# A change to a kernel

A Trainium2 kernel in raw Bass. Each change is traced through the code before it is run; then its result is given, and at the end why.

## The inputs

From the reference program:

~~~python
D_MODEL = 1024
BATCH = 1
SEQ = 256
DEPTH = 2
HEAD_DIM = 64
ROPE_THETA = 10000.0
RET_HEADS = 4
RET_DK = 64
RET_DV = 64
RET_CHUNK = 128
SWA_Q_HEADS = 6
SWA_KV_HEADS = 2
SWA_WINDOW = 128
SWA_BLOCK = 128
MLA_HEADS = 6
MLA_Q_RANK = 384
MLA_KV_RANK = 256
MLA_NOPE = 64
MLA_ROPE = 32
MLA_V = 64
MLA_BLOCK = 128
RET_W = RET_HEADS * RET_DV
SWA_W = SWA_Q_HEADS * HEAD_DIM
MLA_W = MLA_HEADS * MLA_V
D_MIX = RET_W + SWA_W + MLA_W
IN_SIZES = (
    RET_HEADS * RET_DK,
    RET_HEADS * RET_DK,
    RET_W,
    RET_W,
    SWA_Q_HEADS * HEAD_DIM,
    SWA_KV_HEADS * HEAD_DIM,
    SWA_KV_HEADS * HEAD_DIM,
    MLA_Q_RANK,
    MLA_KV_RANK,
    MLA_ROPE,
)
IN_COLS = sum(IN_SIZES)
N_EXPERTS = 16
N_GROUPS = 4
EXPERTS_PER_GROUP = N_EXPERTS // N_GROUPS
TOP_K = 2
D_EXPERT = 256
DEEPNORM_ALPHA = (2 * DEPTH) ** 0.25
DEEPNORM_BETA = (8 * DEPTH) ** -0.25
LN_EPS = 1e-5
RMS_EPS = 1e-6
NEG_INF = -1e30
N_HEADS = 8
N_KV_HEADS = 2
GQA_GROUP = N_HEADS // N_KV_HEADS
def setup_inputs(seed=0):
    out = dict(first_inputs(seed))
    for name, value in second_inputs(seed + 1).items():
        if name != "x":
            out[name + "_2"] = value
    return out
def setup_inputs(seed=0):
    import zlib
    import numpy as np
    out = dict(_drawn_inputs(seed))
    spreads = {}
    factors = {'ret_gn_w': 8.0,
     'swa_sinks': 8.0,
     'mla_q_norm_w': 5.607,
     'mla_kv_norm_w': 5.541,
     'b_gate_2': 8.0,
     'attn_sink_2': 23.925}
    for name, (base, spread) in spreads.items():
        noise = np.random.default_rng([zlib.crc32(name.encode()), seed]).standard_normal(out[name].shape)
        drawn = base * np.exp(spread * noise) if base else spread * noise
        out[name] = __import__('jax').numpy.asarray(drawn.astype(out[name].dtype))
    for name, factor in factors.items():
        out[name] = (out[name] * factor).astype(out[name].dtype)
    return out
~~~

## The kernel

This version passes the check below. Parts that the changes do not touch are left out, as marked.

~~~python
# ... lines 1 to 3 stand in the diff
from contextlib import ExitStack
F32 = mybir.dt.float32
F32R = mybir.dt.float32r
I32 = mybir.dt.int32
ACT = mybir.ActivationFunctionType
ALU = mybir.AluOpType
AX = mybir.AxisListType
P = 128
T = 256
NC = T // P
D = 1024
DK = D // P
DEPTH = 2
ALPHA = (2 * DEPTH) ** 0.25
LN_EPS, RMS_EPS, NEG = 1e-5, 1e-6, -1e30
# ... lines 19 to 29 left out
AQ, AK, AV, PP, GA, GB, IN2 = 0, 512, 640, 768, 1280, 2304, 3328
AH, AG = 8, 2
NU2 = 2816 // FE
# ... lines 33 to 38 stand in the diff
S1_UQ, S1_UKV, S1_RQ, S1_OUT = 6, 8, 10, 14
S1 = S1_OUT + 4
# ... lines 41 to 60 left out
NS = NU2 - 2
A21, A11, A12, A22, S1_OF_A, S2_OF_A, S3_OF_A, S4_OF_A = range(8)
# ... lines 63 to 65 left out
S2_Q = 3 * NU2
# ... lines 67 to 70 left out
S2 = S2_FFN2 + 3 * NU2
# ... lines 72 to 117 left out
CONSTANTS, COMMON, PER_BLOCK = _constants()
# ... lines 119 to 142 left out
    def __init__(self, sem, per_layer, first=0):
        self.sem, self.per_layer, self.first = sem, per_layer, first
    def after(self, l, n):
        return l * self.per_layer + (n + self.first)
def program(nc, a, out):
    ctx = ExitStack()
    with ctx:
        def sb(name, shape, dt=F32):
            return ctx.enter_context(nc.sbuf_tensor("sb_" + name, shape, dt))
# ... lines 152 to 160 left out
        op_hi = sb("op_hi", [P, DK, T], F32R)
        op_lo = sb("op_lo", [P, DK, T], F32R)
# ... lines 163 to 165 left out
        const = sb("const", [P, COMMON])
        per_block = sb("per_block", [P, PER_BLOCK])
        table = sb("table", [P, 2, D])
# ... lines 169 to 194 left out
        with ExitStack() as fast:
            t_raw = fast.enter_context(nc.sbuf_tensor("sb_t_raw", [P, 4, 512], F32))
            a_parts = fast.enter_context(nc.sbuf_tensor("sb_a_parts", [P, 8, P], F32))
            mix_a_hi, mix_a_lo = (fast.enter_context(nc.sbuf_tensor(f"sb_{name}", [P, 7, P], F32R)) for name in ("mix_a_hi", "mix_a_lo"))
            joint = fast.enter_context(nc.sbuf_tensor("sb_joint", [P, 3, 512], F32))
# ... lines 200 to 220 left out
        ident = c("ident")
# ... lines 222 to 270 left out
        es, dsink = take(16), take(16)
# ... lines 272 to 277 stand in the diff
        biased = take(32).rearrange("p (c e) -> p c e", c=NC)
# ... lines 279 to 286 left out
        bank = [ctx.enter_context(nc.psum_tensor(f"bank{i}", [P, 512], F32)) for i in range(8)]
        TPB = 4
# ... lines 289 to 291 left out
        def by_quarter(ch, h, k):
            return bank[(6, 7, 0, 1)[2 * h + k // 2]][:, (k % 2) * P:(k % 2) * P + P]
        def ybank(ch, n):
            return bank[2 * ch + n]
# ... lines 296 to 307 left out
        part_hi, part_lo = signal("part_hi"), signal("part_lo")
        first_ss, first_rstd = signal("first_ss"), signal("first_rstd")
        moe_in = [signal(f"moe_in{i}", 32 * moe_uses(i)) for i in range(0, MOE_RING + MOE_FIRST, 2)]
        F = {}
        for name, n, first in (
# ... lines 313 to 319 left out
            ("mix_c0", 2, 0), ("ln_var", 4, 0), ("ln_rstd", 4, 0), ("ln1", 4, 0), ("table", 64, 0),
            ("sums_out", 4, 0), ("xT_a", 4, 0), ("logit", 8, 0), ("logit_out", 2, 0), ("folded", 2, 0), ("logits", 1, 0), ("routed", 1, 0),
            ("hot", 1, 0), ("counted", 1, 0), ("ranked", 1, 0), ("sized", 1, 0), ("in_slot", 2, 0), ("xs_hi", 4, 0), ("xs_lo0", 2, 0), ("xs_lo", 2, 0),
            ("gathered", 2 * DK, 0), ("xg_a", 4, 0), ("xg_d", 12, 0), ("gates", 1, 0), ("slot", PAIRS, 0), ("of_slot", PAIRS, 0),
# ... lines 324 to 329 stand in the diff
        for name, n, first in (
            ("x_ready", 12, 2), ("cur", 1, 0), ("opT", 16, 0), ("op_hi", 16, 0), ("op_lo", 16, 0),
# ... lines 332 to 334 left out
            ("probs", 2, 0), ("br_c0", 2, 0), ("z", 4, 0), ("br_out", 1, 0), ("out_c0", 2, 0),
# ... lines 336 to 342 stand in the diff
        final_scaled, final_a, final_d = signal("final_scaled"), signal("final_a"), signal("final_d")
# ... lines 344 to 347 left out
        def split_hi(act, raw_count, number, slot, first=HALF, second=HALF, parts=(0, 1)):
# ... lines 349 to 355 left out
        def split_lo(dve, number, slot, first=HALF, second=HALF, parts=(0, 1), on=nc.vector):
# ... lines 357 to 365 left out
        def moe_done(engine, l, s, layers_ago=0):
            done = F["done_b" if s % 2 else "done_a"]
# ... lines 368 to 443 left out
                    sp.wait_ge(F["x_ready"].sem, F["x_ready"].after(l, 0))
                    sp.dma_start(table[:, i, :], a[name][bass.ds(l, 1), :].to_broadcast([P, D])).then_inc(F["table"].sem, 16)
# ... lines 446 to 461 left out
                    sp.wait_ge(F["ln1"].sem, F["ln1"].after(l, 4))
                    sp.dma_start(table[:, i, :], a[name][bass.ds(l, 1), :].to_broadcast([P, D])).then_inc(F["table"].sem, 16)
# ... lines 464 to 510 left out
                sp.wait_ge(G["x_ready"].sem, G["x_ready"].after(l, 0))
# ... lines 512 to 551 left out
                pool.sem_inc(F["x_ready"].sem, 1)
# ... lines 553 to 578 left out
                pool.wait_ge(F["proj"].sem, F["proj"].after(l, 6))
# ... lines 580 to 599 left out
                pool.wait_ge(F["proj"].sem, F["proj"].after(l, 8))
# ... lines 601 to 620 left out
                    pool.wait_ge(F["ln_var"].sem, F["ln_var"].after(l, n + 1))
                    nc.gpsimd.tensor_tensor(lrstd[:, n % 2:n % 2 + 1], lve[:, n % 2:n % 2 + 1], half[:, 0:1], ALU.pow).then_inc(F["ln_rstd"].sem, 1)
# ... lines 623 to 626 left out
                pool.wait_ge(F["x_ready"].sem, F["x_ready"].after(DEPTH, 2 * ch - 2))
                pool.sem_inc(G["x_ready"].sem, 1)
# ... lines 629 to 639 left out
                pool.wait_ge(G["proj"].sem, G["proj"].after(l, 4))
# ... lines 641 to 656 left out
        def _(pe):
            pe.wait_ge(ident_in.sem, 16)
            def wait(S, name, l, n):
                pe.wait_ge(S[name].sem, S[name].after(l, n))
# ... lines 661 to 687 left out
            def transposes_c(S, ch, ready, place=lambda ch, h, k: bank[TPB + 2 * ch + h][:, k * P:k * P + P], halves_of=range(2)):
                for h in halves_of:
                    ready(h)
                    for k in range(4):
                        o = (4 * h + k) * P
                        i = nc.tensor.transpose(place(ch, h, k), x[:, ch, o:o + P], ident)
                    i.then_inc(S["opT"].sem, 1)
# ... lines 695 to 700 stand in the diff
                        at = (slot + s) % RING
# ... lines 702 to 709 stand in the diff
                            before(0, 0)
                            for k in range(4):
                                i = nc.tensor.matmul(dst(0), op_lo[:, k, 0:P], tile(at, 512, 2, k, 0, 512)[0], start=False, stop=False)
# ... lines 713 to 766 left out
            def fast_down(slot, names, opening=False, closing=False):
                for name in names:
                    of_a, direct, of_b, b = FAST[name]
                    w = tile(slot, D, 1, direct[0], 512 * direct[1], 512) if direct else (t_hi[:, of_b, :], t_lo[:, of_b, :])
                    i = products(bank[b][:, :], mix_a_hi[:, of_a - 1, :], mix_a_lo[:, of_a - 1, :], *w, opening, closing)
                return i
# ... lines 773 to 775 left out
            by_chunk, by_half = ((0, 0), (0, 1), (1, 0), (1, 1)), ((0, 0), (1, 0), (0, 1), (1, 1))
            def units(S, l, base, per_layer, j0, count, n0, before, parts, between=None, paired=True):
                num = lambda j: slab_number(base, per_layer, l, j)
                run = n0 // NU2
                mixed, plain = ((1, 0), (0, 0), (0, 1), (1, 1)), ((0, 0), (1, 0), (0, 1), (1, 1))
                up_slot, down_slot = (j0 + 2) % RING, (j0 + 4) % RING
# ... lines 782 to 807 left out
                def fast_unit(u, first):
# ... lines 809 to 811 left out
                        fast_down(down_slot, (2, 3)).then_inc(S["direct_done"].sem, 1)
# ... lines 813 to 818 left out
                    fast_down(down_slot, (6, 7), first).then_inc(slab_done.sem, 1)
# ... lines 820 to 823 left out
                j = j0 + 3 * u - 1
# ... lines 825 to 837 stand in the diff
                    self.S, self.l, self.release, self.n = S, l, release, 0
# ... lines 839 to 844 left out
                def done(self, i):
# ... lines 846 to 855 left out
            for l in range(DEPTH):
                jobs = Jobs(F, l, RELEASE1)
                num = lambda j: slab_number(0, S1, l, j)
                def x_transposed(ch, halves_of=range(2)):
                    def ready(h):
                        if l > 0:
                            wait(F, "x_ready", l, 2 * ch + h - 3)
                        elif h == 0:
                            pe.wait_ge(x_in[ch].sem, 16)
                    transposes_c(F, ch, ready, halves_of=halves_of)
                def x_ready(*turns):
                    def before(ch, t):
# ... lines 868 to 870 left out
                        if t % 4 == 0:
                            wait(F, "op_lo", l, 2 * ch + t // 4 + 1)
                    return before
                def block1(b, j, before=None, halves=range(2), first_half=False):
                    n = BLOCKS1[b][1]
                    at = 2 * (b % 2)
# ... lines 877 to 891 stand in the diff
                nc.tensor.transpose(bank[7][:, 0:n], rows_of[:, :], ident[0:n, 0:n]).then_inc(F["cols"].sem, 1)
# ... lines 893 to 1028 left out
                        i.then_inc(F["opT"].sem, 1)
# ... lines 1030 to 1221 left out
                def general():
# ... lines 1223 to 1240 left out
                    pe.sem_inc(F["slot"].sem, PAIRS)
                    pe.sem_inc(F["y0_a"].sem, PAIRS)
                    pe.sem_inc(F["y0_b"].sem, PAIRS)
# ... lines 1244 to 1248 left out
            for l in range(DEPTH):
# ... lines 1250 to 1255 stand in the diff
                        pe.wait_ge(part_lo.sem, 2 * ch + t // 4 + 1)
                    if t % 4 == 2:
                        wait(G, "op_lo", l, 2 * ch + t // 4 + 1)
                def transposes_h(h, banks, part):
                    for n in (2 * h, 2 * h + 1):
                        for ch in range(NC):
                            if n == 2 * h:
                                wait(G, "x_ready", l, part + ch + 1)
# ... lines 1264 to 1266 left out
                        i.then_inc(G["opT"].sem, 1)
                def pairs_ready(n0, banks=None, part=None):
                    def before(ch, t):
                        if ch == 0 and t % 2 == 0:
                            wait(G, "op_lo", l, n0 + t // 2 + 1)
                        if banks is not None and ch == 1 and t == 0:
# ... lines 1273 to 1280 stand in the diff
                units(G, l, BASE2, S2, 0, NU2, 0, first_ready, by_half, lambda: transposes_h(0, TPB, 0))
# ... lines 1282 to 1362 left out
                        i.then_inc(G["opT"].sem, 1)
# ... lines 1364 to 1395 left out
        def _(act):
            def wait(S, name, l, n):
                act.wait_ge(S[name].sem, S[name].after(l, n))
# ... lines 1399 to 1403 left out
            def units_hi(S, l, base, per_layer, j0, count, n0, col, more=True, second=lambda: None):
                num = lambda j: slab_number(base, per_layer, l, j)
                ring = per_layer // RING
                def ahead(j_fixed, u, parts=(0, 1)):
                    split_hi(act, l * (16 * ring) + u * 16 + 16 * (base // RING + j_fixed // RING + 1),
                             l * per_layer + u * 3 + (base + j_fixed), j_fixed % RING, parts=parts)
                def silu(u, last_slab, chunks=range(NC), of=lambda ch: bank[HB + ch]):
                    for ch in chunks:
# ... lines 1412 to 1415 left out
                        nc.scalar.activation(sg[:, ch, :], of(ch)[:, 0:FE], ACT.Silu,
                                             scale=1.0 if col is None else col(ch)).then_inc(S["sg"].sem, 1)
                run = n0 // NU2
                slot = (j0 + 4) % RING
                def direct_hi(u):
                    for i, part in enumerate((slice(0, 512), slice(D, 2 * D))):
                        act.wait_ge(raw_in[slot][i].sem, l * (16 * ring) + u * 16 + 16 * (base // RING + (j0 + 4) // RING + 1))
                        last = nc.scalar.activation(whi[slot][:, part], raw[slot][:, part], ACT.Copy)
                    last.then_inc(S["direct_hi"].sem, 1)
                def last_hi_of(n, b):
                    wait(S, "aT", l, n)
                    nc.scalar.activation(last_hi.rearrange("p f t -> p (f t)"), b[:, :], ACT.Copy).then_inc(S["a_hi"].sem, 1)
                def t_part(part):
# ... lines 1429 to 1438 stand in the diff
                    nc.scalar.activation(a_parts[:, 0:4, :].rearrange("p i t -> p (i t)"), b[:, :], ACT.Copy).then_inc(S["a_in"].sem, 1)
                one = lambda ch: bank[HB]
                silu(0, num(j0 + 1), (0,))
                ahead(j0 + 3, 0)
                second()
                silu(0, num(j0 + 1), (1,), lambda ch: first_up_bank(n0, ch))
# ... lines 1445 to 1453 stand in the diff
                direct_hi(1)
                with act.Fori(2, count - 1) as u:
                    operands_hi(u - 1)
                    silu(u, num(u * 3 + j0), (0,), one)
                    wait(S, "direct_done", l, u + (run * NS - 1))
# ... lines 1459 to 1467 left out
                ahead(j0 + 2, u)
                silu(u, num(u * 3 + j0), (1,), one)
                last_hi_of(n0 + count, bank[HB])
# ... lines 1471 to 1476 stand in the diff
                    nc.scalar.activation(hi[:, 4 * h:4 * h + 4, ch * P:ch * P + P], bank[banks + 2 * ch + h][:, :].rearrange("p (k t) -> p k t", k=4),
                                         ACT.Copy).then_inc(S["op_hi"].sem, 1)
            for l in range(DEPTH):
# ... lines 1480 to 1487 left out
                        nc.scalar.activation(proj[:, ch, c0:c0 + n], bank[at + ch][:, 0:n], ACT.Copy).then_inc(F["proj"].sem, 1)
# ... lines 1489 to 1512 left out
                if l == 0:
                    act.wait_ge(slab_done.sem, 1)
                    act.wait_ge(raw_in[0][0].sem, 16)
                    for h, made in enumerate((first_hi, hi_made)):
                        tile_of = slice(512 * h, 512 * h + 512)
                        nc.scalar.activation(whi[0][:, tile_of], raw[0][:, tile_of], ACT.Copy).then_inc(made.sem, 1)
                        operand_hi_c(F, l, h, TPB, ((0, h),))
                    hi1(0, 0, (1,))
# ... lines 1521 to 1527 stand in the diff
                block_out(0, 0)
# ... lines 1529 to 1531 left out
                for n, (c0, w) in enumerate(((CQ, 384), (CKV, 256))):
                    for ch in range(NC):
                        act.drain()
                        nc.scalar.activation(rot1[:, 0:w], proj[:, ch, c0:c0 + w], ACT.Square, accum_out=ss_raw1[:, 2 * n + ch:2 * n + ch + 1]).then_inc(F["ss_raw"].sem, 1)
# ... lines 1536 to 1546 left out
                for h in range(2):
                    act.wait_ge(slab_done.sem, slab_number(0, S1, l, S1_UQ + h) + 1 + RING)
                    for ch in range(NC):
                        nc.scalar.activation(proj[:, ch, MQ + 288 * h:MQ + 288 * h + 288], bank[2 + 4 * h + ch][:, 0:288], ACT.Copy,
                                             scale=mla_rstd[:, ch:ch + 1]).then_inc(F["mla_q"].sem, 1)
# ... lines 1552 to 1602 left out
                def sums_out(ch, nh):
# ... lines 1604 to 1607 left out
                    nc.scalar.activation(sums_of[:, ch, 512 * nh:512 * nh + 512], ybank(ch, nh)[:, :], ACT.Copy).then_inc(F["sums_out"].sem, 1)
# ... lines 1609 to 1662 left out
                with act.Else():
                    act.sem_inc(F["xT2"].sem, 4)
                    for p in range(PAIRS):
# ... lines 1666 to 1670 left out
                        for n in range(2 * NC):
                            r, o = slice(SEATS * n, SEATS * n + SEATS), P + 2 * p + n % 2
                            nc.scalar.activation(slot_gates[r, p:p + 1], bank[5][r, o:o + 1], ACT.Copy)
                        nc.scalar.activation(of_slot[p], bank[5][:, 0:P], ACT.Copy).then_inc(F["of_slot"].sem, 1)
                        for nh in range(2) if p else ():
                            down_hi(p - 1, nh)
# ... lines 1677 to 1682 stand in the diff
                        act.drain()
                        if stage == 0:
                            wait(G, "x_ready", l, 0)
                        nc.scalar.activation(proj[:, ch, GA:GA + D], x[:, ch, :], ACT.Square, accum_out=ss_raw2[:, ch:ch + 1]).then_inc(G["ss_raw"].sem, 1)
                def operand_hi_k(stage, banks=TPB):
                    for n in range(4):
                        wait(G, "opT", l, (0, 4, 12)[stage] + n + 1)
                        for k in range(2):
                            t = 2 * n + k
                            i = nc.scalar.activation(op_hi[:, t, :], bank[banks + n][:, k * T:k * T + T], ACT.Copy,
                                                     scale=cur2[:, 8 * stage + t:8 * stage + t + 1])
                        i.then_inc(G["op_hi"].sem, 1)
                def column(ch):
                    return rms2[:, ch:ch + 1]
# ... lines 1697 to 1710 stand in the diff
                            moe_done(act, DEPTH, last_use(WHI_SLOT[2]), 1)
# ... lines 1712 to 1718 left out
                units_hi(G, l, BASE2, S2, 0, NU2, 0, column, second=lambda: wait(G, "rstd", l, 1))
# ... lines 1720 to 1730 left out
                        nc.scalar.activation(proj[:, ch, c0:c0 + n], bank[at + ch][:, 0:n], ACT.Copy, scale=column(ch)).then_inc(G["proj"].sem, 1)
# ... lines 1732 to 1800 left out
                act.wait_ge(G["x_ready"].sem, G["x_ready"].after(DEPTH - 1, 8 + part))
# ... lines 1802 to 1812 left out
        def _(dve):
            tt, ts, stt = nc.vector.tensor_tensor, nc.vector.tensor_scalar, nc.vector.scalar_tensor_tensor
            def wait(S, name, l, n):
                dve.wait_ge(S[name].sem, S[name].after(l, n))
# ... lines 1817 to 1820 left out
            def slab_is_done(number):
                dve.wait_ge(slab_done.sem, number + 1 + RING)
            def units_lo(S, l, base, per_layer, j0, count, n0, col):
                def ahead(j_fixed, u, parts=(0, 1)):
                    split_lo(dve, l * per_layer + u * 3 + (base + j_fixed), j_fixed % RING, parts=parts)
# ... lines 1826 to 1830 left out
                run = n0 // NU2
                slot = (j0 + 4) % RING
                number = lambda u: slab_number(base, per_layer, l, u * 3 + (j0 + 4))
                def weight_sums(u):
                    dve.drain()
                    for i in range(2):
                        dve.wait_ge(raw_in[slot][i].sem, l * (16 * S2 // RING) + u * 16 + 16 * ((BASE2 + j0 + 4) // RING + 1))
                    b11, b12, b21, b22 = (raw[slot][:, o:o + 512] for o in range(0, SLAB, 512))
                    t1, t2, t3, t4 = (t_raw[:, i, :] for i in (T1_OF_B, T2_OF_B, T3_OF_B, T4_OF_B))
                    tt(t1, b12, b11, ALU.subtract)
                    tt(t3, b22, b12, ALU.subtract)
# ... lines 1842 to 1848 stand in the diff
                        i = tt(wlo[slot][:, part], raw[slot][:, part], whi[slot][:, part].bitcast(F32), ALU.subtract)
                    i.then_inc(S["down_read"].sem, 1)
                def t_part(u, part):
                    two = slice(2 * part, 2 * part + 2)
                    dve.wait_ge(hi_made.sem, number(u) * 2 + (part + 1))
                    tt(t_lo[:, two, :], t_raw[:, two, :], t_hi[:, two, :].bitcast(F32), ALU.subtract).then_inc(lo_made.sem, 1)
                def sums_of_a(u):
                    wait(S, "a_in", l, u + run * NS)
                    of = lambda i: a_parts[:, i, :]
                    tt(of(S1_OF_A), of(A21), of(A22), ALU.add)
                    tt(of(S3_OF_A), of(A11), of(A21), ALU.subtract)
# ... lines 1860 to 1870 stand in the diff
                    tt(last_lo.rearrange("p f t -> p (f t)"), b[:, :],
                       last_hi.rearrange("p f t -> p (f t)").bitcast(F32), ALU.subtract).then_inc(S["a_lo"].sem, 1)
                def halved(ch, nh, y):
                    v = x[:, ch, 512 * nh:512 * nh + 512]
                    return stt(out=v, in0=y, scalar=0.5, in1=v, op0=ALU.mult, op1=ALU.add)
# ... lines 1876 to 1879 left out
                ahead(j0 + 3, 0, (1,))
                ahead(j0 + 4, 0)
# ... lines 1882 to 1889 stand in the diff
                ahead(j0 + 3, 1, (1,))
                slab_is_done(number(0))
                halved(1, 1, bank[3][:, :])
                direct_lo(1)
                with dve.Fori(2, count - 1) as u:
# ... lines 1895 to 1900 left out
                    ahead(j0 + 3, u, (0,))
                    sums_of_a(u)
                    ahead(j0 + 3, u, (1,))
# ... lines 1904 to 1910 stand in the diff
                tt(u2, bank[5][:, :], p1, ALU.add)
# ... lines 1912 to 1922 stand in the diff
                halved(0, 1, bank[7][:, :])
                halved(1, 1, bank[7][:, :])
                dve.drain()
                return lambda j_fixed: ahead(j_fixed, count - 1)
            def operand_lo_c(S, l, n0, banks, order=((0, 0), (0, 1), (1, 0), (1, 1)), hi=op_hi, lo=op_lo):
                for n, (ch, h) in enumerate(order):
                    wait(S, "op_hi", l, n0 + n + 1)
# ... lines 1930 to 1939 stand in the diff
                        i = stt(out=op_lo[:, t, tok], in0=by_quarter(ch, h, k), scalar=cur2[:, t:t + 1],
# ... lines 1941 to 1947 stand in the diff
                at = 0
# ... lines 1949 to 1952 left out
            for l in range(DEPTH):
# ... lines 1954 to 2086 left out
                mix_lo(3, AT1["o_mla"] + 1, 7, 1)
                mix_lo(4, AT1["T_ro"], 0, 2, True)
# ... lines 2089 to 2119 stand in the diff
                        stt(out=rw_g[n], in0=bank[4][:, NE * n:NE * n + NE].unsqueeze(1).to_broadcast([P, DK, NE]), scalar=-1.0 / D, in1=rw_g[n],
                            op0=ALU.mult, op1=ALU.add)
                    nc.vector.tensor_copy(tails, bank[4][:, DEPTH * NE:2 * DEPTH * NE]).then_inc(rw_centred.sem, 1)
                def second_pass(nh):
                    v = x[:, 1, 512 * nh:512 * nh + 512]
                    stt(out=v, in0=v, scalar=lrstd[:, 1:2], in1=table[:, 1, 512 * nh:512 * nh + 512], op0=ALU.mult, op1=ALU.add).then_inc(F["ln1"].sem, 1)
                def logits():
                    wait(F, "folded", l, 2)
                    for ch in range(NC):
                        i = stt(out=biased[:, ch, :], in0=bank[5][:, NE * ch:NE * ch + NE], scalar=lrstd[:, ch:ch + 1],
# ... lines 2130 to 2136 stand in the diff
                    v = x[:, ch, 512 * h:512 * h + 512].rearrange("p (q j) -> p j q", j=4)
                    tt(lo, v, hi.bitcast(F32), ALU.subtract).then_inc(F["xs_lo"].sem, 1)
# ... lines 2139 to 2212 left out
                with dve.Else():
# ... lines 2214 to 2227 left out
                            late_out(2 * p + 2)
# ... lines 2229 to 2240 stand in the diff
                   -1.0, None, ALU.mult)
                def operand_lo_k(stage, banks=TPB, tiles=range(4)):
                    for n in tiles:
                        wait(G, "op_hi", l, (0, 4, 12)[stage] + n + 1)
# ... lines 2245 to 2248 left out
                        i.then_inc(G["op_lo"].sem, 1)
# ... lines 2250 to 2252 left out
                def ffn_residual(run, last_slab, order, parts):
                    for m in parts:
                        ch, nh = order[m]
                        if m < 3:
                            wait(G, "y_part", l, 3 * run + m + 1)
                        else:
                            slab_is_done(last_slab)
                        v = x[:, ch, 512 * nh:512 * nh + 512]
                        stt(out=v, in0=ybank(ch, nh)[:, :], scalar=0.5, in1=v, op0=ALU.mult, op1=ALU.add).then_inc(G["x_ready"].sem, 1)
                by_chunk, by_half = ((0, 0), (0, 1), (1, 0), (1, 1)), ((0, 0), (1, 0), (0, 1), (1, 1))
# ... lines 2263 to 2273 left out
                else:
# ... lines 2275 to 2277 left out
                    operand_lo_k(0, TPB, (2, 3))
# ... lines 2279 to 2286 stand in the diff
                operand_lo_k(1, TPB, (2, 3))
# ... lines 2288 to 2397 left out
                    tt(v, bank[4 + 2 * ch + nh][:, :], v, ALU.add).then_inc(G["x_ready"].sem, 1)
# ... lines 2399 to 2406 left out
                lo2(l, S2_FFN2 + 2)
                following = units_lo(G, l, BASE2, S2, S2_FFN2, NU2, NU2, column)
                if l < DEPTH - 1:
                    layer_columns(l + 1, VECTORS2, cur2, 7 * DEPTH).then_inc(G["cur"].sem, 1)
                    following(S2_FFN2 + 3)
                    ffn_residual(1, num(S2 - 1), by_half, range(3))
                    number = num(S2 - 1)
                    last_part = lambda l=l, residual=ffn_residual, number=number: residual(1, number, by_half, (3,))
            def scaled(ch, nh):
                cols_of = slice(512 * nh, 512 * nh + 512)
                tt(normed[:, ch, cols_of], x[:, ch, cols_of], table[:, 0, cols_of], ALU.mult).then_inc(final_scaled.sem, 1)
            def final(ch, nh):
                dve.wait_ge(final_rstd.sem, ch + 1)
                v = normed[:, ch, 512 * nh:512 * nh + 512]
                ts(v, v, rms2[:, ch:ch + 1], None, ALU.mult).then_inc(final_d.sem, 1)
# ... lines 2422 to 2456 left out
~~~

## The check

Each version is built for the chip and then run in the instruction-level simulator with its race detector on. The run must end, and the outputs must be finite and agree with the reference within bounds. A version can fail by a data race, a semaphore race, a deadlock, NaN or inf, wrong values, a read of memory that it has not written, or a refusal by the build. The simulator fills memory that was never written with NaN and refuses most reads of bytes that still belong to an earlier tile.

## Change 1, to the kernel above

~~~diff
--- before.py
+++ after.py
@@ -1,3 +1,4 @@
+import math
 import numpy as np
 import concourse.bass as bass
 from concourse import mybir
@@ -33,6 +34,8 @@
 POOLS = (2, 4, 8, 16)
 GATES = (GB, GB + 512, GA, GA + 512)
 RING = 3
+ROOT = math.isqrt(D)
+assert ROOT * ROOT == D
 SLAB = 2048
 HALF = SLAB // 2
 BLOCKS1 = [(SV, 512), (CKV, 288), (SQ, 512), (RQ, 512), (RV, 512)]
@@ -272,6 +275,7 @@
         gn = take(8 * 3)
         stats = take(24).rearrange("p (c n) -> p c n", c=NC)
         mv = take(4).rearrange("p (c n) -> p c n", c=NC)
+        chunk_sums, chunk_shift, chunk_squares = stats[:, 1, 0:2], stats[:, 1, 2:3], stats[:, 1, 3:5]
         lve = take(2)
         lrstd = take(2)
         scores = take(32).rearrange("p (c e) -> p c e", c=NC)
@@ -324,6 +328,7 @@
             ("sg", PAIRS, 0), ("a", PAIRS, 0), ("aT", PAIRS, 0), ("aT_out", PAIRS, 0),
             ("done_a", MOE // 2, MOE // 2), ("done_b", MOE // 2, MOE // 2), ("y0_a", PAIRS, 0), ("y0_b", PAIRS, 0),
             ("y_hi", 2 * PAIRS, 0), ("y_lo", 2 * PAIRS, 0), ("y", 4, 0), ("turned", 4, 0), ("xT2", 4, 0),
+            ("x_part", 1, 0), ("opT_part", 1, 0), ("op_hi_part", 1, 0), ("ln_square", 3, 0),
         ):
             F[name] = signal("f_" + name, n, first)
         G = {}
@@ -336,7 +341,7 @@
             ("bgate", 16, 0), ("poolw", 16, 0), ("ss_raw", 6, 0),
             ("h_c0", 2 * NU2, 0), ("sg", 4 * NU2, 0), ("a", 4 * NU2, 0),
             ("aT", 2 * NU2, 0), ("a_hi", 2 * NU2, 0), ("a_lo", 2 * NU2, 0), ("y_part", 6, 0),
-            ("direct_done", 2 * NS, 0), ("direct_hi", 2 * NS, 0), ("down_read", 2 * NS, 0), ("t_made", 2 * NS, 0), ("a_in", 2 * NS, 0), ("s_made", 2 * NS, 0),
+            ("direct_done", 2 * NS, 0), ("direct_hi", 2 * NS, 0), ("down_read", 2 * NS, 0), ("a_in", 2 * NS, 0), ("sums_made", 2 * NS, 0),
         ):
             G[name] = signal("g_" + name, n, first)
         final_ss, final_rstd = signal("final_ss"), signal("final_rstd")
@@ -695,6 +700,17 @@
             def kept_busy(times, n, src, b=TPB):
                 for _ in range(times):
                     nc.tensor.matmul(bank[b][:, 0:n], ident, src, start=True, stop=True)
+            def turned_by_quarters(S, l, place):
+                for times, n in ((2, 512), (1, 256)):
+                    kept_busy(times, n, const[:, 0:n], 7 if l < DEPTH - 1 else 5)
+                for quarter in range(2):
+                    if quarter == 0:
+                        wait(F, "x_part", l, 1)
+                    else:
+                        wait(F, "x_ready", l + 1, -3)
+                    for k in (2 * quarter, 2 * quarter + 1):
+                        i = nc.tensor.transpose(place(0, 0, k), x[:, 0, k * P:k * P + P], ident)
+                    i.then_inc((F["opT_part"] if quarter == 0 else S["opT"]).sem, 1)
             def slabs_by_chunk(number, slot, dst, c0_signal, before, paired, hi_ready=None):
                 for ch in range(NC):
                     for s in range(2):
@@ -702,8 +718,11 @@
                         if ch == 0:
                             slab_ready(number + s)
                         if hi_ready is not None and ch == s == 0:
-                            hi_ready()
                             for k in range(4):
+                                if k % 2 == 0:
+                                    hi_ready(k // 2)
+                                if k == 3:
+                                    hi_ready(2)
                                 wh, wl = tile(at, 512, 2, k, 0, 512)
                                 nc.tensor.matmul(dst(0), op_hi[:, k, 0:P], wh, start=k == 0, stop=False)
                                 nc.tensor.matmul(dst(0), op_hi[:, k, 0:P], wl, start=False, stop=False)
@@ -825,13 +844,12 @@
                 def last_parts():
                     a_ready(u)
                     slab_ready(num(j + 2))
-                    fast_down(down_slot, (1, 6, 7), closing=True)
+                    fast_down(down_slot, (1, 6, 7), closing=True).then_inc(S["direct_done"].sem, 1)
                 up_by_chunk(S, l, num(j), up_slot, u, n0, lambda ch: bank[HB], up_ready(u), last_parts)
                 fast_down(down_slot, (5,), closing=True)
                 fast_down(down_slot, (2,))
                 unit_transposes(S, l, n0 + count, bank[HB], plain)
                 fast_down(down_slot, (3, 4)).then_inc(slab_done.sem, 1)
-                pe.sem_inc(S["direct_done"].sem, 1)
                 last_down(S, l, num(j + 3), (j0 + 5) % RING, n0 + count, parts, between)
             class Jobs:
                 def __init__(self, S, l, release):
@@ -877,15 +895,22 @@
                     for h in halves:
                         slab(num(j + h), (j + h) % RING, n, range(4 * h, 4 * h + 4), lambda ch: bank[at + ch][:, 0:n],
                              h == 0, h == 1, F["blk_c0"] if h else None, before=before, first_half=first_half and h == 0)
+                def first_hi_ready(piece):
+                    if piece == 0:
+                        wait(F, "op_hi_part", l - 1, 1)
+                    elif piece == 1:
+                        wait(F, "op_hi", l, 1)
+                    else:
+                        x_transposed(0, (1,))
                 if l == 0:
                     kept_busy(5, P, ident)
-                x_transposed(0)
-                if l == 0:
+                    x_transposed(0)
                     kept_busy(7, P, ident, 3)
                     block1(0, 0, x_ready((0, 2), (0, 2)), first_half=True)
                 else:
+                    turned_by_quarters(F, l - 1, lambda ch, h, k: bank[TPB + k // 2 * 2][:, k % 2 * P:k % 2 * P + P])
                     slabs_by_chunk(num(0), 0, lambda ch: bank[ch][:, :], F["blk_c0"], x_ready((0, DK - 2), (0, DK - 1)), False,
-                                   lambda: wait(F, "op_hi", l, 1))
+                                   first_hi_ready)
                 block1(1, 2)
                 pe.wait_ge(cols_in.sem, 16 * (len(VECTORS1) + len(VECTORS2) + len(NORM1)))
                 n = COLS + 2 * DK * DEPTH
@@ -1250,6 +1275,8 @@
                 jobs = Jobs(G, l, RELEASE2)
                 num = lambda j: slab_number(BASE2, S2, l, j)
                 def normed_ready(ch, t):
+                    if (ch, t) == (0, 2):
+                        transposes_c(G, 0, lambda h: wait(F, "x_ready", DEPTH, h - 3), by_quarter, (1,))
                     if (ch, t) in ((0, DK - 1), (1, 0)):
                         transposes_c(G, 1, lambda h: wait(F, "x_ready", DEPTH, h - 1), by_quarter, (ch,))
                     if t % 4 == 0:
@@ -1273,8 +1300,8 @@
                             transposes_h(1, banks, part)
                     return before
                 if l == 0:
-                    transposes_c(G, 0, lambda h: wait(F, "x_ready", DEPTH, h - 3), by_quarter)
-                    kept_busy(2, P, ident, 5)
+                    turned_by_quarters(G, DEPTH - 1, by_quarter)
+                    kept_busy(4, P, ident, 5)
                     first_ready = normed_ready
                 else:
                     first_ready = pairs_ready(0, TPB, -2)
@@ -1429,10 +1456,9 @@
                     nc.scalar.activation(t_hi[:, 2 * part:2 * part + 2, :], t_raw[:, 2 * part:2 * part + 2, :], ACT.Copy).then_inc(hi_made.sem, 1)
                 def operands_hi(u):
                     act.wait_ge(slab_done.sem, num(u * 3 + (j0 + 4)) + 1)
-                    wait(S, "t_made", l, u + run * NS)
+                    wait(S, "sums_made", l, u + run * NS)
+                    nc.scalar.activation(mix_a_hi[:, :, :], a_parts[:, A11:S4_OF_A + 1, :], ACT.Copy).then_inc(S["a_hi"].sem, 1)
                     t_part(0)
-                    wait(S, "s_made", l, u + run * NS)
-                    nc.scalar.activation(mix_a_hi[:, :, :], a_parts[:, A11:S4_OF_A + 1, :], ACT.Copy).then_inc(S["a_hi"].sem, 1)
                     t_part(1)
                 def turned_in(u, b):
                     wait(S, "aT", l, u + (n0 + 1))
@@ -1445,9 +1471,8 @@
                 ahead(j0 + 4, 0)
                 silu(1, num(j0 + 3), (0,))
                 last_hi_of(n0 + 1, first_up_bank(n0, 1))
-                ahead(j0 + 2, 1, (0,))
+                ahead(j0 + 2, 1)
                 silu(1, num(j0 + 3), (1,))
-                ahead(j0 + 2, 1, (1,))
                 ahead(j0 + 3, 1)
                 turned_in(1, bank[HB])
                 act.wait_ge(slab_done.sem, num(j0 + 7) + 1)
@@ -1471,6 +1496,18 @@
                 if more:
                     ahead(j0 + 3, count - 1)
                     ahead(j0 + 4, count - 1)
+            unread = lambda nh: proj[:, 1, GA + 512 * nh:GA + 512 * nh + 512]
+            def chunk_mean(l):
+                for nh in range(2):
+                    wait(F, "y", l, 2 * nh + 2)
+                    nc.scalar.activation(unread(nh), ybank(1, nh)[:, :], ACT.Copy, scale=-1.0 / (ROOT * D), accum_out=chunk_sums[:, nh:nh + 1])
+                act.drain()
+                nc.scalar.activation(chunk_shift, chunk_sums[:, 0:1], ACT.Identity, bias=chunk_sums[:, 1:2])
+                act.drain()
+                nc.scalar.activation(mv[:, 1, 0:1], chunk_shift, ACT.Copy, scale=-1.0 * ROOT).then_inc(F["ln_square"].sem, 1)
+            def chunk_square(l, nh):
+                nc.scalar.activation(unread(nh), ybank(1, nh)[:, :], ACT.Square, scale=1.0 / ROOT, bias=chunk_shift,
+                                     accum_out=chunk_squares[:, nh:nh + 1]).then_inc(F["ln_square"].sem, 1)
             def operand_hi_c(S, l, n0, banks, order=((0, 0), (0, 1), (1, 0), (1, 1)), hi=op_hi):
                 for n, (ch, h) in enumerate(order):
                     wait(S, "opT", l, n0 + n + 1)
@@ -1521,7 +1558,13 @@
                     operand_hi_c(F, l, 2, TPB, ((1, 0), (1, 1)))
                     hi1(0, 1)
                 else:
-                    operand_hi_c(F, l, 0, TPB)
+                    wait(F, "opT_part", l - 1, 1)
+                    two_tiles = lambda b: b[:, 0:2 * P].rearrange("p (k t) -> p k t", k=2)
+                    nc.scalar.activation(op_hi[:, 0:2, 0:P], two_tiles(bank[TPB]), ACT.Copy).then_inc(F["op_hi_part"].sem, 1)
+                    wait(F, "opT", l, 1)
+                    nc.scalar.activation(op_hi[:, 2:4, 0:P], two_tiles(bank[TPB + 2]), ACT.Copy).then_inc(F["op_hi"].sem, 1)
+                    chunk_square(l - 1, 1)
+                    operand_hi_c(F, l, 1, TPB, ((0, 1), (1, 0), (1, 1)))
                 moe_done(act, l, last_use(WHI_SLOT[2]), 1)
                 hi1(l, 2)
                 hi1(l, 3)
@@ -1677,6 +1720,8 @@
                     for nh in range(2):
                         following(1, (nh,))
                         down_hi(PAIRS - 1, nh)
+                chunk_mean(l)
+                chunk_square(l, 0)
             for l in range(DEPTH):
                 def squares(stage):
                     for ch in range(NC):
@@ -1697,14 +1742,21 @@
                 wait(G, "cur", l, 1)
                 if l == 0:
                     for n in range(4):
-                        wait(G, "opT", l, n + 1)
+                        if n:
+                            wait(G, "opT", l, n + 1)
+                        else:
+                            wait(F, "opT_part", DEPTH - 1, 1)
                         ch, h = n // 2, n % 2
                         for k in range(4):
+                            if n == 0 and k == 2:
+                                wait(G, "opT", l, 1)
                             t = 4 * h + k
                             i = nc.scalar.activation(op_hi[:, t, ch * P:ch * P + P], by_quarter(ch, h, k), ACT.Copy, scale=cur2[:, t:t + 1])
                             if k == 1:
                                 i.then_inc(part_hi.sem, 1)
                         i.then_inc(G["op_hi"].sem, 1)
+                        if n == 0:
+                            chunk_square(DEPTH - 1, 1)
                         if h == 1:
                             nc.scalar.activation(proj[:, ch, GA:GA + D], x[:, ch, :], ACT.Square, accum_out=ss_raw2[:, ch:ch + 1]).then_inc(G["ss_raw"].sem, 1)
                         if n == 1:
@@ -1842,7 +1894,7 @@
                     dve.drain()
                     tt(t2, b22, t1, ALU.subtract)
                     dve.drain()
-                    tt(t4, b21, t2, ALU.subtract).then_inc(S["t_made"].sem, 1)
+                    tt(t4, b21, t2, ALU.subtract)
                 def direct_lo(u):
                     wait(S, "direct_hi", l, u + run * NS)
                     for part in (slice(0, 512), slice(D, 2 * D)):
@@ -1860,11 +1912,11 @@
                     dve.drain()
                     tt(of(S2_OF_A), of(S1_OF_A), of(A11), ALU.subtract)
                     dve.drain()
-                    tt(of(S4_OF_A), of(A12), of(S2_OF_A), ALU.subtract).then_inc(S["s_made"].sem, 1)
+                    tt(of(S4_OF_A), of(A12), of(S2_OF_A), ALU.subtract).then_inc(S["sums_made"].sem, 1)
                 def operands_lo(u):
-                    t_part(u, 0)
                     wait(S, "a_hi", l, u + (n0 + 1))
                     tt(mix_a_lo[:, :, :], a_parts[:, A11:S4_OF_A + 1, :], mix_a_hi[:, :, :].bitcast(F32), ALU.subtract).then_inc(S["a_lo"].sem, 1)
+                    t_part(u, 0)
                     t_part(u, 1)
                 def last_lo_of(n, b):
                     wait(S, "a_hi", l, n)
@@ -1882,8 +1934,8 @@
                 wait(S, "aT", l, n0 + 1)
                 activations(1, (0,))
                 last_lo_of(n0 + 1, first_up_bank(n0, 1))
+                ahead(j0 + 2, 1)
                 activations(1, (1,))
-                ahead(j0 + 2, 1)
                 ahead(j0 + 3, 1, (0,))
                 weight_sums(1)
                 sums_of_a(1)
@@ -1904,7 +1956,7 @@
                 u = count - 1
                 operands_lo(u - 1)
                 activations(u, (0,), one)
-                slab_is_done(number(u - 1) - 2)
+                wait(S, "direct_done", l, run * NS + NS)
                 p1, u2, u3 = (joint[:, i, :] for i in range(3))
                 nc.vector.tensor_copy(p1, bank[3][:, :])
                 dve.drain()
@@ -1912,11 +1964,11 @@
                 halved(0, 0, p1)
                 dve.drain()
                 tt(u3, bank[6][:, :], u2, ALU.add)
+                halved(0, 1, u2)
+                ahead(j0 + 2, u)
                 activations(u, (1,), one)
-                ahead(j0 + 2, u)
+                halved(1, 0, u3)
                 last_lo_of(n0 + count, bank[HB])
-                halved(0, 1, u2)
-                halved(1, 0, u3)
                 halved(1, 1, u3)
                 slab_is_done(number(u - 1))
                 dve.drain()
@@ -1930,10 +1982,11 @@
                     part = (slice(None), slice(4 * h, 4 * h + 4), slice(ch * P, ch * P + P))
                     tt(lo[part], bank[banks + 2 * ch + h][:, :].rearrange("p (k t) -> p k t", k=4), hi[part].bitcast(F32),
                        ALU.subtract).then_inc(S["op_lo"].sem, 1)
-            def scaled_lo(ch, halves_of=range(2)):
+            def scaled_lo(ch, halves_of=range(2), tiles=range(4)):
                 for h in halves_of:
-                    dve.wait_ge(part_hi.sem, 2 * ch + h + 1)
-                    for k in range(4):
+                    if 0 in tiles:
+                        dve.wait_ge(part_hi.sem, 2 * ch + h + 1)
+                    for k in tiles:
                         if k == 2:
                             dve.wait_ge(G["op_hi"].sem, G["op_hi"].after(0, 2 * ch + h + 1))
                         t, tok = 4 * h + k, slice(ch * P, ch * P + P)
@@ -1941,7 +1994,8 @@
                                 in1=op_hi[:, t, tok].bitcast(F32), op0=ALU.mult, op1=ALU.subtract)
                         if k == 1:
                             i.then_inc(part_lo.sem, 1)
-                    i.then_inc(G["op_lo"].sem, 1)
+                    if 3 in tiles:
+                        i.then_inc(G["op_lo"].sem, 1)
             def row_max(dst, src):
                 nc.vector.tensor_reduce(dst, src, axis=AX.X, op=ALU.max, negate=True)
             def layer_columns(l, vectors, cur, row):
@@ -2089,31 +2143,32 @@
                 lo1(l, 15)
                 lo1(l, 16)
                 lo1(l, 17)
-                def layer_norm(n0, there, done, between=None, last=None):
-                    wait(F, "table", l, 16 * (n0 + 2))
+                def layer_norm(there, done, last):
+                    wait(F, "table", l, 32)
                     for ch in range(NC):
                         for nh in range(2):
                             there(ch, nh)
                             nc.vector.bn_stats(stats[:, ch, 6 * nh:6 * nh + 6], ybank(ch, nh)[:, :])
-                            if ch and between is not None:
-                                between(nh)
                         dve.drain()
                         nc.vector.bn_aggr(mv[:, ch, :], stats[:, ch, :])
                         dve.drain()
                         ts(lve[:, ch:ch + 1], mv[:, ch, 1:2], LN_EPS, None, ALU.add).then_inc(F["ln_var"].sem, 1)
                         for nh in range(2):
-                            cols_of = slice(512 * nh, 512 * nh + 512)
-                            stt(out=x[:, ch, cols_of], in0=ybank(ch, nh)[:, :], scalar=mv[:, ch, 0:1], in1=table[:, 0, cols_of],
-                                op0=ALU.subtract, op1=ALU.mult)
+                            first_norm_pass(ch, nh)
                         dve.drain()
-                        wait(F, "ln_rstd", l, n0 + ch + 1)
-                        if ch and last is not None:
+                        wait(F, "ln_rstd", l, ch + 1)
+                        if ch:
                             last()
                             break
                         for nh in range(2):
-                            v, cols_of = x[:, ch, 512 * nh:512 * nh + 512], slice(512 * nh, 512 * nh + 512)
-                            stt(out=v, in0=v, scalar=lrstd[:, ch:ch + 1], in1=table[:, 1, cols_of],
-                                op0=ALU.mult, op1=ALU.add).then_inc(F[done].sem, 1)
+                            last_norm_pass(ch, 512 * nh).then_inc(F[done].sem, 1)
+                def first_norm_pass(ch, nh):
+                    cols_of = slice(512 * nh, 512 * nh + 512)
+                    stt(out=x[:, ch, cols_of], in0=ybank(ch, nh)[:, :], scalar=mv[:, ch, 0:1], in1=table[:, 0, cols_of],
+                        op0=ALU.subtract, op1=ALU.mult)
+                def last_norm_pass(ch, o, n=512):
+                    v = x[:, ch, o:o + n]
+                    return stt(out=v, in0=v, scalar=lrstd[:, ch:ch + 1], in1=table[:, 1, o:o + n], op0=ALU.mult, op1=ALU.add)
                 if l == 0:
                     dve.wait_ge(rw_total.sem, 1)
                     for n in range(DEPTH):
@@ -2130,7 +2185,7 @@
                                 in1=tails[:, NE * l:NE * l + NE], op0=ALU.mult, op1=ALU.add)
                     i.then_inc(F["logits"].sem, 1)
                     second_pass(0)
-                layer_norm(0, lambda ch, nh: wait(F, "sums_out", l, 2 * ch + nh + 1), "ln1", last=logits)
+                layer_norm(lambda ch, nh: wait(F, "sums_out", l, 2 * ch + nh + 1), "ln1", logits)
                 def token_lo(ch, h):
                     wait(F, "xs_hi", l, 2 * ch + h + 1)
                     lo, hi = (t[:, ch, 4 * h:4 * h + 4, :] for t in (xs_lo, xs_hi))
@@ -2229,12 +2284,45 @@
                     following(1, (0,))
                     for nh in range(2):
                         down_lo(PAIRS - 1, nh)
-                def next_lo(h):
-                    if l < DEPTH - 1:
-                        operand_lo_c(F, l + 1, h, TPB, ((0, h),))
-                    else:
-                        scaled_lo(0, (h,))
-                layer_norm(2, lambda ch, nh: wait(F, "y", l, 2 * nh + ch + 1), "x_ready", next_lo)
+                wait(F, "table", l, 64)
+                for nh in range(2):
+                    wait(F, "y", l, 2 * nh + 1)
+                    nc.vector.bn_stats(stats[:, 0, 6 * nh:6 * nh + 6], ybank(0, nh)[:, :])
+                dve.drain()
+                nc.vector.bn_aggr(mv[:, 0, :], stats[:, 0, :])
+                dve.drain()
+                ts(lve[:, 0:1], mv[:, 0, 1:2], LN_EPS, None, ALU.add).then_inc(F["ln_var"].sem, 1)
+                first_norm_pass(0, 0)
+                dve.drain()
+                wait(F, "ln_rstd", l, 3)
+                last_norm_pass(0, 0, 256).then_inc(F["x_part"].sem, 1)
+                last_norm_pass(0, 256, 256).then_inc(F["x_ready"].sem, 1)
+                first_norm_pass(0, 1)
+                dve.drain()
+                if l < DEPTH - 1:
+                    last_norm_pass(0, 512).then_inc(F["x_ready"].sem, 1)
+                    wait(F, "op_hi", l + 1, 1)
+                    for k, b in ((0, bank[TPB]), (2, bank[TPB + 2])):
+                        i = tt(op_lo[:, k:k + 2, 0:P], b[:, 0:2 * P].rearrange("p (k t) -> p k t", k=2), op_hi[:, k:k + 2, 0:P].bitcast(F32), ALU.subtract)
+                    i.then_inc(F["op_lo"].sem, 1)
+                else:
+                    scaled_lo(0, (0,), (0, 1))
+                    last_norm_pass(0, 512).then_inc(F["x_ready"].sem, 1)
+                    scaled_lo(0, (0,), (2, 3))
+                wait(F, "ln_square", l, 1)
+                first_norm_pass(1, 0)
+                wait(F, "ln_square", l, 3)
+                stt(out=lve[:, 1:2], in0=chunk_squares[:, 0:1], scalar=LN_EPS, in1=chunk_squares[:, 1:2], op0=ALU.add, op1=ALU.add).then_inc(F["ln_var"].sem, 1)
+                if l < DEPTH - 1:
+                    operand_lo_c(F, l + 1, 1, TPB, ((0, 1),))
+                    first_norm_pass(1, 1)
+                else:
+                    first_norm_pass(1, 1)
+                    scaled_lo(0, (1,))
+                dve.drain()
+                wait(F, "ln_rstd", l, 4)
+                for nh in range(2):
+                    last_norm_pass(1, 512 * nh).then_inc(F["x_ready"].sem, 1)
                 dve.wait_ge(lo_made.sem, 2 * RING + 2 * slab_number(0, S1, l + 1, 2))
             for l in range(DEPTH):
                 ts(nsink[:, 0:16].rearrange("p (c h) -> p c h", c=NC), sinks2[:, bass.ds(l, 1), :].to_broadcast([P, NC, AH]),
@@ -2279,8 +2367,9 @@
                     mean_squares(0)
                     lo2(l, 2)
                 following = units_lo(G, l, BASE2, S2, 0, NU2, 0, column)
+                ffn_residual(0, num(S2_Q - 1), by_half, range(2))
                 following(3)
-                ffn_residual(0, num(S2_Q - 1), by_half, range(3))
+                ffn_residual(0, num(S2_Q - 1), by_half, (2,))
                 operand_lo_k(1, TPB, (0, 1))
                 ffn_residual(0, num(S2_Q - 1), by_half, (3,))
                 following(4)
~~~

### Trace

1. Hunks in order.
 - `ROOT = 32`, with its assert.
 - Views `chunk_sums`, `chunk_shift`, `chunk_squares` over `stats[:, 1, 0:5]`.
 - New signals `x_part`, `opT_part`, `op_hi_part`, `ln_square`; `t_made` and `s_made` become `sums_made`.
 - PE: `turned_by_quarters`, indexed `hi_ready`, `direct_done` moved onto `fast_down(down_slot, (1, 6, 7))`, new block-0 start, `normed_ready` at (0, 2).
 - ACT: order in `operands_hi`; whole `ahead(j0 + 2, 1)`; `chunk_mean`, `chunk_square`; split first `op_hi`.
 - DVE: `operands_lo` order, the tail of `units_lo`, `scaled_lo` tiles, a rewritten second layer norm, split `ffn_residual`.

2. Arithmetic of chunk 1. The scale `-1.0 / (ROOT * D)` gives two half sums adding to -mean/32; `chunk_shift` is that, and `mv[:, 1, 0:1]` is -32 times it, the mean. The square is (y/32 - mean/32)², summed over 1024 columns: the variance. `stt` adds LN_EPS and both halves. The values agree with `bn_aggr`.

3. Is each small value visible? The accumulators are drained before the Identity, and the Identity is drained before its readers. DVE reads `mv` after `ln_square` 1 and the squares after 3. Increments are one from `chunk_mean` and two from `chunk_square`, matching per-layer 3. `stats[:, 1]` has five floats in use, and its old DVE reads belong to the first norm, before the MoE produced `y`.

4. PSUM reads by two engines. `ybank(1, 0)` is bank 2 and `ybank(1, 1)` bank 3. `wait(F, "ln_square", l, 1)` alone would let `first_norm_pass(1, 0)` read bank 2 while `chunk_square(l, 0)` reads it, and the Trainium skill counts two reads of one bank and quadrant as a collision. What precedes on DVE? In layer 0, `wait(F, "op_hi", l + 1, 1)`; ACT raises that with the copy from bank 6, which its strict FIFO places after `chunk_square(l, 0)`. In layer 1, `scaled_lo(0, (0,), (2, 3))` waits for G `op_hi` 1, also later on ACT than that square. While ACT squares bank 3, DVE is on bank 2; `first_norm_pass(1, 1)` follows `ln_square` 3. During `chunk_mean` DVE is on banks 0 and 1. Closed in both branches.

5. `x_ready` counts. There are still four increments: columns 256-511, columns 512-1023, then two for chunk 1; so -3, -2, -1, 0. Columns 0-255 go by `x_part`. `turned_by_quarters` waits for `x_part`, then `x_ready` -3; half 1 waits -2; chunk 1 waits -1 and 0. Pool's forward `2 * ch - 2` also matches.

6. Layer 1 start on PE. Quarter 0 goes to bank 4, quarter 1 to bank 6, columns 0-255. ACT copies bank 4 while PE writes bank 6. DVE reads both after `op_hi` 1. The matmul into bank 0 waits for `op_hi_part`, which follows `x_part`, which follows `first_norm_pass(0, 0)`: bank 0 is free. Bank 1 is last read by `first_norm_pass(0, 1)`, before `x_ready` -2, and chunk 1 comes later still. Bank 6 is rewritten for chunk 1 only after `x_ready` -1, after the DVE `op_lo` read.

7. Deadlock there? PE at k = 3 waits for `x_ready` -2; DVE gives it before waiting for `op_hi`. ACT then runs `chunk_square(l - 1, 1)` on data already present and waits for `opT` 2, which PE gives at k = 3. DVE gets `op_hi` 2 for `operand_lo_c(F, l + 1, 1, ...)`. Counts 1 then 2, 3, 4 agree with the old four.

8. The last MoE into the G phase. `by_quarter` places half 0 in banks 6 and 7, half 1 in 0 and 1. ACT waits `opT_part`, copies bank 6, raises `part_hi` 1, waits G `opT` 1, copies bank 7. DVE uses bank 6 after `part_hi` and bank 7 after `op_hi`. Half 1 into banks 0, 1 waits for `x_ready` -2, after both chunk-0 norm reads. PE at (0, 0) needs `part_lo` 1, which DVE gives before the rest; at (0, 7) it needs `x_ready` -1, which needs G `op_hi` 2, already served by the transposes at (0, 2). No cycle.

9. `kept_busy` now writes bank 7 (layer 0) or 5 (layer 1) with no wait in front. Are old readers of these banks done? The final combine matmuls, which precede on PE, consume the split results of the MoE; the lines assigning its scratch banks are left out, so this stays open, without a conflict in printed code. The matmul is 512 wide at most, one bank, fp32 on both sides.

10. `sums_made` replacing `t_made`. DVE has t4 before `sums_of_a(1)`, with drains inside; the loop's `weight_sums` call is among left-out lines. After the single wait ACT writes `mix_a_hi`, then `t_hi` parts 0 and 1. DVE follows the same order: `a_hi`, then `hi_made`. Neither waits on something behind the other.

11. Moved `direct_done`. ACT at u = 2 wants 1 and at u = count-2 wants NS-1, so the tail increment is number NS, exactly what `wait(S, "direct_done", l, run * NS + NS)` asks. DVE then reads banks 3, 5, 6: `u2 = bank[5] + p1`, `u3 = bank[6] + u2`. In the seven-product scheme those are products 1, 6, 7, just closed. Product 5, made later, fits bank 7, read after `slab_is_done(number(u - 1))`. The `FAST` table itself is left out; the sums agree with that mapping. `last_down` needs the last `a_lo`, made by DVE after it copied bank 3.

12. `ahead(j0 + 2, 1)` whole before `silu(1, ..., (1,))` on ACT, and before `activations(1, (1,))` on DVE. It reuses the slot of slab j0+2, a weight slab of the unit's up product, whose finish does not need `silu(1, ..., (1,))`, which comes after it. The tail order on DVE now equals ACT's `ahead(j0 + 2, u)` then `silu(u, ..., (1,))`. `ffn_residual(..., range(2))` needs only `y_part` 1 and 2, while `following(3)` prepares slab S2_Q, used later.

13. DVE hazards in the new norm: each `first_norm_pass` is followed by a drain before the `last_norm_pass` on its columns. `ln_var` is 4 per layer, and `ln_rstd` waits 1, 2, 3, 4. `unread` writes `proj[:, 1, GA:GA + 1024]` on ACT; later printed writes there are also ACT's. An aliased MoE use is not printed.

14. Forecast: no printed line yields a failure. The riskiest new access is `first_norm_pass(1, 0)` on bank 2, closed by the earlier `op_hi` wait. The remaining doubt is the unguarded `kept_busy` bank and the unprinted use of `proj`. A pass is expected.

Verdict before the run: it passes the check (chance of passing: 74 in 100).

### Result

The version failed with a data race.

~~~text
RaceCondition: Single-core race (core 0)
READ(sb_joint) without proper synchronization with prior op WRITE(sb_joint) which is DVE instruction #636, but this READ is only synchronized with DVE instructions through #635.
Prior Instruction I-11486 : DVE TensorTensor out=[dt.float32@sb_joint_set+1024:[[1536, 128], [1, 512]]] in=[dt.float32@bank6_set:[[512, 128], [1, 512]], dt.float32@sb_joint_set+512:[[1536, 128], [1, 512]]] op=AluOpType.add 
Current Instruction I-11494 : DVE TensorScalarPtr out=[dt.float32@sb_x_set+1024:[[2048, 128], [1, 512]]] in=[dt.float32@sb_joint_set+1024:[[1536, 128], [1, 512]], 0.5, dt.float32@sb_x_set+1024:[[2048, 128], [1, 512]]] op0=AluOpType.mult reverse0=False op1=AluOpType.add reverse1=False apply_transpose=False is_tensor_scalar_addr=False is_scalar_tensor_tensor=True is_tensor_tensor_scan=False negate_second_output=False 
~~~

## Trying a fix

The message names a DVE read of `sb_joint` at 1024, which is `u3`, by `halved(1, 0, u3)`, whose output is `sb_x` at 1024. Its writer is DVE #636, `tt(u3, bank[6][:, :], u2, ALU.add)`; the read is ordered only after DVE work through #635. The drain in front of the add covers `u2`, not `u3`. Before the change `last_lo_of` stood between them. Its `a_hi` wait likely followed the later DVE activation through PE and ACT, and so ordered the add. The change moved `halved(1, 0, u3)` above it. The repair must make `u3` visible there; a drain directly before the read keeps the new order and also serves `halved(1, 1, u3)`. `u2`, `p1` and the printed norm passes already have a drain before their readers.

~~~diff
--- before.py
+++ after.py
@@ -1968,4 +1968,5 @@
                 ahead(j0 + 2, u)
                 activations(u, (1,), one)
+                dve.drain()
                 halved(1, 0, u3)
                 last_lo_of(n0 + count, bank[HB])
~~~

The drain stands after the write of `u3` and before both of its readers, so #636 has finished when either reads. It waits only for DVE work already issued, changes no semaphore count and takes no space, so it cannot form a cycle. What remains is a fault that this one hid: the new second layer norm, the unguarded `kept_busy` banks and the scratch use of `proj` come later in the program and rest partly on left-out lines. Chance of passing: 77 in 100.

The patched version passed the check.

The run confirms that the drain closes the reported race and that it hid no second failure; the patched version was not run on a chip. The patch cures the fault and keeps the change. Returning that read below `last_lo_of` would likely do too. The forecast's "come later in the program" is false: the norm and `kept_busy` precede the G units. The old `a_hi` chain rests partly on left-out lines.

## Why change 1 failed

The rule, from the message, is that DVE queue order alone does not order a same-engine read after write: a drain or a covering semaphore wait has to stand between. Before the change, the wait inside `last_lo_of` likely supplied it, since the transposes behind `aT` likely wait for the DVE's own `activations`. Part of that chain is left out.

On a chip the Trainium skill's Vector engine page says such a pair needs a semaphore, but measured that one intervening DVE op removes the stale read. `halved(0, 1, u2)` intervenes, so likely only the checker objects; this was not run on a chip.

The trace in hindsight. Step 11 went wrong. It quoted "`u2 = bank[5] + p1`, `u3 = bank[6] + u2`" and checked only that PE had closed the banks. It never asked what orders the write of `u3` with its first reader. Step 12 visited the same tail and compared only the order of `ahead` and `activations`. Step 13 checked drains in the new norm alone and left the other moved DVE code unexamined. Step 14's "no printed line yields a failure" is therefore false.

The diff prints most of what was needed: a drain before `tt(u3, ...)`, none printed between it and `halved(1, 0, u3)`, and that reader moved from below `last_lo_of` to above it. The bodies of `activations` and `split_lo`, which run in between, are left out; that nothing in them orders the pair is known from the message. The definition of `last_lo_of` prints the `wait(S, "a_hi", l, n)` that the reader lost.

Step 11 also tied products 1, 6, 7 to banks 3, 5, 6 and product 5 to bank 7 although `FAST` is left out; that mapping is unproved. The trace named no second fault, and the patched version showed none.

To carry over. When a same-engine reader on DVE is moved above a call, check whether a semaphore wait or a drain inside that call was what ordered it after its producer. If so, look for a drain or another covering wait between producer and reader in the new order.
